# A change to a kernel

A Trainium2 kernel in raw Bass. Each change is traced through the code before it is run; then its result is given, and at the end why.

## The inputs

From the reference program:

~~~python
D_MODEL = 1024
BATCH = 1
SEQ = 512
DEPTH = 1
GMLP_WIDTH = 512
GMLP_GROUPS = 4
GMLP_GROUP_DIM = GMLP_WIDTH // GMLP_GROUPS
CHUNK = 128
ATTN_PATTERNS = ((128, 1), (512, 4), (2048, 16))
N_ATTN_GROUPS = len(ATTN_PATTERNS)
HEADS_PER_GROUP = 4
HEAD_DIM = 128
ATTN_GROUP_WIDTH = HEADS_PER_GROUP * HEAD_DIM
ATTN_WIDTH = N_ATTN_GROUPS * ATTN_GROUP_WIDTH
ROPE_DIM = HEAD_DIM // 4
ROPE_THETA = 500000.0
N_BRANCHES = 2
D_FF = 4 * D_MODEL
D_IN = 2 * GMLP_WIDTH + 3 * ATTN_WIDTH + N_BRANCHES * D_MODEL
NORM_EPS = 1e-6
MASK_VALUE = -1e30
DEPTH_2 = 2
CHUNK_2 = 64
N_MIXERS = 4
N_A = len(range(0, DEPTH_2, N_MIXERS))
N_B = len(range(1, DEPTH_2, N_MIXERS))
N_C = len(range(2, DEPTH_2, N_MIXERS))
N_D = len(range(3, DEPTH_2, N_MIXERS))
EPS = 1e-6
Q_BLOCK = 128
MLA_HEADS = 16
MLA_NOPE = 64
MLA_ROPE = 32
MLA_QK = MLA_NOPE + MLA_ROPE
MLA_V = 64
MLA_Q_RANK = 384
MLA_KV_RANK = 256
ROPE_BASE = 10000.0
ML_HEADS = 4
ML_QK = D_MODEL // 8
ML_V = D_MODEL // 4
def setup_inputs(seed=0):
    out = dict(first_inputs(seed))
    for name, value in second_inputs(seed + 1).items():
        if name != "x":
            out[name + "_2"] = value
    return out
def setup_inputs(seed=0):
    import zlib
    import numpy as np
    out = dict(_drawn_inputs(seed))
    spreads = {}
    factors = {'b_gate': 8.0,
     'ln_v_bias': 4.227,
     'norm_mix_2': 4.472,
     'norm_ffn_2': 3.105,
     'mla_q_norm_2': 8.0,
     'mla_kv_norm_2': 8.0,
     'mla_q_gain_2': 8.0,
     'mla_k_gain_2': 8.0,
     'mlstm_head_norm_2': 8.0}
    for name, (base, spread) in spreads.items():
        noise = np.random.default_rng([zlib.crc32(name.encode()), seed]).standard_normal(out[name].shape)
        drawn = base * np.exp(spread * noise) if base else spread * noise
        out[name] = __import__('jax').numpy.asarray(drawn.astype(out[name].dtype))
    for name, factor in factors.items():
        out[name] = (out[name] * factor).astype(out[name].dtype)
    return out
~~~

## The kernel

This version passes the check below. Parts that the changes do not touch are left out, as marked.

~~~python
from contextlib import ExitStack
import concourse.bass as bass
from concourse import mybir
P = 128
S = 512
D = 1024
NT = S // P
KD = D // P
UC = 2048
GW = 512
NG = 3
NH = 4
DH = 128
# ... lines 14 to 16 left out
MH, MQK, MNOPE, MROPE, MV = 16, 96, 64, 32, 64
QR, KVR = 384, 256
LH, LQK, LV = 4, 128, 256
# ... lines 20 to 30 left out
AX = mybir.AxisListType
MUL, ADD, SUB, MAXOP, BYP = ALU.mult, ALU.add, ALU.subtract, ALU.max, ALU.bypass
class Count:
    def __init__(self, handle):
        self.sem, self.base = handle, 0
    def at(self, n):
        return self.base + n
    def passed(self, n):
        self.base += n
# ... lines 40 to 49 left out
def plan_units(A):
# ... lines 51 to 53 left out
    def add(groups, *views):
        off, pieces = 0, []
# ... lines 56 to 61 left out
    at = {}
# ... lines 63 to 87 left out
        at[name] = len(units)
# ... lines 89 to 91 left out
        at[name] = len(units)
# ... lines 93 to 107 left out
    for hg in range(4):
# ... lines 109 to 114 left out
    hq, hv = LH * LQK, LH * LV
    for h in range(LH):
# ... lines 117 to 125 left out
def build(nc, A, out, stop_after=99):
    with ExitStack() as ctx:
        def sb(name, shape, dt=F32):
            return ctx.enter_context(nc.sbuf_tensor(name, shape, dt))
        def count(name):
            return Count(ctx.enter_context(nc.semaphore(name)))
        units, at = plan_units(A)
        ld_total, groups_total, per = [], [], [0, 0]
        g = 0
        for u, un in enumerate(units):
            per[u % 2] += 16 * len(un.pieces)
            ld_total.append(per[u % 2])
            g += un.groups
            groups_total.append(g)
        RAW = sb("raw_weights", [P, 2, UC])
        WH = sb("weights_hi", [P, 2, UC], F32R)
        WL = sb("weights_lo", [P, 2, UC], F32R)
        NTH = sb("norm_T_hi", [P, KD, S], F32R)
        NTL = sb("norm_T_lo", [P, KD, S], F32R)
        AH = sb("act_T_hi", [P, 8, S], F32R)
        AL = sb("act_T_lo", [P, 8, S], F32R)
        X = sb("residual", [P, NT, D])
        IDENT = sb("ident", [P, P])
# ... lines 149 to 160 stand in the diff
        (C_PRE, C_MLP, C_N0, C_F0, C_N1, C_F1, C_HEAD, C_GATE) = range(8)
        C_MISC, NCOL = 9, 9 * KD + QR // P + KVR // P
        def col(which, k):
            return COLS[:, which, k:k + 1]
        w_ld = [ctx.enter_context(nc.semaphore(f"weights_landed{i}")) for i in range(2)]
# ... lines 166 to 171 stand in the diff
        sq = count("squares_summed")
        ms = count("mean_squares")
        rt = count("roots")
        rs = count("rstd_ready")
        xn = count("normed_tiles")
        tp = count("transposed")
        th = count("T_hi_made")
        tl = count("T_lo_made")
        ev = count("psum_evacuated")
        v1 = count("vector_step")
        resid = count("residual_updated")
        fr = count("relu_made")
        fs = count("square_made")
# ... lines 185 to 188 left out
        ropes = count("roped")
        sc = count("scores_done")
        smk = count("scores_masked")
        smx = count("score_max_ready")
        pex = count("probs_ready")
        ptr = count("probs_transposed")
        pte = count("probs_T_in_sbuf")
        pvd = count("values_done")
        ond = count("heads_normed")
        rcp = count("denominators_inverted")
        otd = count("heads_transposed")
        a1 = count("act_step")
        bcd = count("rows_broadcast")
        def load_unit(sp, u):
            if u >= 2:
                sp.wait_ge(w_lo, u - 1)
            for off, k, n, view in units[u].pieces:
                sp.dma_start(RAW[:, u % 2, off:off + k * n].rearrange("p (k n) -> p k n", k=k),
                             view).then_inc(w_ld[u % 2], 16)
        def split_hi(act, u):
            act.wait_ge(w_ld[u % 2], ld_total[u])
            if u >= 2:
                act.wait_ge(gemm, groups_total[u - 2])
            c = units[u].cols
            act.activation(WH[:, u % 2, 0:c], RAW[:, u % 2, 0:c], ACT.Copy).then_inc(w_hi, 1)
        def split_lo(dve, u):
            dve.wait_ge(w_hi, u + 1)
            c = units[u].cols
            dve.tensor_tensor(WL[:, u % 2, 0:c], RAW[:, u % 2, 0:c],
                              WH[:, u % 2, 0:c].bitcast(F32), SUB).then_inc(w_lo, 1)
# ... lines 219 to 223 left out
        def group_T(pe, u, off, step, kt, bank, srch, srcl, k0=0, width=S):
# ... lines 225 to 229 left out
        def group_N(pe, u, off, step, n, kt, out_ap, t, srch, srcl, k0=0):
            for k in range(kt):
                w = slice(off + k * step, off + k * step + n)
                tt = slice(t * P, t * P + P)
                mm = mm3(pe, out_ap, srch[:, k0 + k, tt], srcl[:, k0 + k, tt],
                         WH[:, u % 2, w], WL[:, u % 2, w], k == 0, k == kt - 1)
            return mm.then_inc(gemm, 1)
# ... lines 237 to 274 left out
        def norm_T(src, which, rms=True):
            XN = SCR[:, 0:NT * D].rearrange("p (t d) -> p t d", t=NT) if rms else src
            ssum, mean, root, rstd = (SM[:, i * NT:i * NT + NT] for i in range(4))
            with nc.Block() as block:
                @block.scalar
                def _(act):
                    if rms:
                        for t in range(NT):
                            act.activation(XN[:, t, :], src[:, t, :], ACT.Square,
                                           accum_out=ssum[:, t:t + 1]).then_inc(sq.sem, 1)
# ... lines 285 to 467 left out
                    def scores(h, t):
                        i = NT * h + t
                        if t == 0:
                            pe.wait_ge(ropes.sem, ropes.at(NG * (h + 1)))
                        if i:
                            pe.wait_ge(pte.sem, pte.at(2 * i))
                            pe.wait_ge(bcd.sem, bcd.at(i))
                        for g in range(NG):
                            lo, hi = key_tiles(g, t)
                            mm = pe.matmul(PS[:, 2 + g, 0:(hi - lo) * P], QK[:, h % 2, g, 0, t * P:t * P + P],
                                           QK[:, h % 2, g, 1, lo * P:hi * P], start=True, stop=True)
                        mm.then_inc(sc.sem, 1)
                    def turn(h, t):
                        i, js = NT * h + t, tiles(t)
                        pe.wait_ge(pex.sem, pex.at(i + 1))
                        for n2 in range(len(js)):
                            mm = pe.transpose(PS[:, 2 + n2 // 4, (n2 % 4) * P:(n2 % 4) * P + P],
                                              SB[:, n2 * P:n2 * P + P], IDENT[:, :])
                            if n2 % 4 == 3 or n2 == len(js) - 1:
                                mm.then_inc(ptr.sem, 1)
                    def values(h, t):
                        i, js = NT * h + t, tiles(t)
                        if t == 0:
                            pe.wait_ge(ev.sem, ev.at(NFILL * (h + 1)))
                        pe.wait_ge(pte.sem, pte.at(2 * i + 2))
                        pe.wait_ge(bcd.sem, bcd.at(i + 1))
                        if i:
                            pe.wait_ge(ond.sem, ond.at(i))
                        for n2, (g, j) in enumerate(js):
                            mm = pe.matmul(PS[:, 5, 0:P], PT[:, n2 * P:n2 * P + P], VN[:, h % 2, j, g * P:g * P + P],
                                           start=n2 == 0, stop=n2 == len(js) - 1)
                        mm.then_inc(pvd.sem, 1)
# ... lines 500 to 757 left out
        def ffn(name, up, down, gain, last=False):
# ... lines 759 to 848 left out
            G = SCR[:, 4096:4096 + D]
            JUNK = SCR[:, 5120:6144]
            ssum, mean, root, rstd = (SM[:, i * NT:i * NT + NT] for i in range(4))
# ... lines 852 to 889 left out
        def mla_down():
            u0 = at["mla_down"]
            gb = groups_total[u0 - 1]
            CQ = SCR[:, 0:1536].rearrange("p (t e) -> p t e", t=NT)
            CKV = SCR[:, 1536:2560].rearrange("p (t e) -> p t e", t=NT)
            KR = SCR[:, 2560:2688].rearrange("p (t e) -> p t e", t=NT)
            JUNK = SCR[:, 5760:8832]
            ssum, mean, root, rstd = (SM[:, i * 8:i * 8 + 8] for i in range(4))
            with nc.Block() as block:
                loads(block, u0, u0 + 3)
                @block.tensor
                def _(pe):
# ... lines 902 to 912 left out
                    for k in range(5):
                        src, kk = (CQ, k) if k < 3 else (CKV, k - 3)
# ... lines 915 to 918 left out
                def _(act):
                    for j in range(3):
                        split_hi(act, u0 + j + 1)
                    for t in range(NT):
                        act.wait_ge(gemm, gb + 16)
                        act.activation(JUNK[:, 384 * t:384 * t + 384], PS[:, t, 0:QR], ACT.Square,
                                       accum_out=ssum[:, t:t + 1]).then_inc(sq.sem, 1)
                        act.activation(JUNK[:, 1536 + 256 * t:1792 + 256 * t], PS[:, 4 + t, 0:KVR], ACT.Square,
                                       accum_out=ssum[:, 4 + t:5 + t]).then_inc(sq.sem, 1)
                    act.wait_ge(ms.sem, ms.at(2))
                    act.activation(root, mean, ACT.Sqrt).then_inc(rt.sem, 1)
                    for k in range(5):
                        act.wait_ge(tp.sem, tp.at(k + 1))
                        act.activation(AH[:, k, :], PS[:, k, :], ACT.Copy, scale=col(C_MISC, k)).then_inc(th.sem, 1)
                @block.vector
                def _(dve):
                    for j in range(3):
                        split_lo(dve, u0 + j + 1)
                    dve.wait_ge(sq.sem, sq.at(8))
                    dve.tensor_scalar(mean[:, 0:4], ssum[:, 0:4], 1.0 / QR, EPS, MUL, ADD).then_inc(ms.sem, 1)
                    dve.tensor_scalar(mean[:, 4:8], ssum[:, 4:8], 1.0 / KVR, EPS, MUL, ADD).then_inc(ms.sem, 1)
                    dve.wait_ge(rt.sem, rt.at(1))
                    dve.reciprocal(rstd, root).then_inc(rs.sem, 1)
                    dve.wait_ge(rs.sem, rs.at(1))
                    for t in range(NT):
                        dve.tensor_scalar(CQ[:, t, :], PS[:, t, 0:QR], rstd[:, t:t + 1], None, MUL).then_inc(xn.sem, 1)
                        dve.tensor_scalar(CKV[:, t, :], PS[:, 4 + t, 0:KVR], rstd[:, 4 + t:5 + t], None, MUL).then_inc(xn.sem, 1)
                        dve.tensor_copy(KR[:, t, :], PS[:, 4 + t, KVR:KVR + MROPE]).then_inc(xn.sem, 1)
                    for k in range(5):
                        dve.wait_ge(th.sem, th.at(k + 1))
                        dve.scalar_tensor_tensor(AL[:, k, :], PS[:, k, :], col(C_MISC, k),
                                                 AH[:, k, :].bitcast(F32), MUL, SUB).then_inc(tl.sem, 1)
            sq.passed(8); ms.passed(2); rt.passed(1); rs.passed(1); xn.passed(12)
            tp.passed(5); th.passed(5); tl.passed(5)
# ... lines 953 to 1129 stand in the diff
            GN = SCR[:, 128:160].rearrange("p (t n) -> p t n", t=NT)
            GI, LF, NB, RA, RNA, RNM, ONE = (SCR[0:LH, 512 + 512 * i:1024 + 512 * i] for i in range(7))
            with nc.Block() as block:
                @block.sync
                def _(sp):
                    sp.dma_start(WR, A["mlstm_w_if_2"][0].rearrange("(k p) n -> p k n", p=P)).then_inc(stage_ld.sem, 16)
                    sp.dma_start(BI, A["mlstm_b_if_2"][0:1, :].to_broadcast([P, 2 * LH])).then_inc(stage_ld.sem, 16)
                    sp.dma_start(SEL[:, :, :], A["c_sel"]).then_inc(stage_ld.sem, 16)
                @block.scalar
                def _(act):
                    act.wait_ge(stage_ld.sem, stage_ld.at(48))
                    act.activation(WFH[:, :], SCR[:, 0:64], ACT.Copy).then_inc(a1.sem, 1)
                    act.wait_ge(v1.sem, v1.at(2))
                    act.activation(GN, GN, ACT.Tanh, scale=1.0 / CAP).then_inc(a1.sem, 1)
                    act.wait_ge(tp.sem, tp.at(2))
                    act.activation(LF, PS[0:LH, 2, :], ACT.Exp, scale=-1.0).then_inc(a1.sem, 1)
                    act.wait_ge(a1.sem, a1.at(3))
                    act.activation(LF, LF, ACT.Ln, bias=1.0).then_inc(a1.sem, 1)
                    act.wait_ge(tp.sem, tp.at(3))
                    act.activation(EM, PS[:, 3, 0:32].rearrange("p (t n) -> p t n", t=NT)[:, :, 4:8], ACT.Exp).then_inc(a1.sem, 1)
                @block.vector
                def _(dve):
                    dve.memset(ONE, 1.0).then_inc(bcd.sem, 1)
                    dve.wait_ge(a1.sem, a1.at(1))
                    dve.tensor_tensor(WFL[:, :], SCR[:, 0:64], WFH[:, :].bitcast(F32), SUB).then_inc(v1.sem, 1)
                    dve.wait_ge(otd.sem, otd.at(1))
                    dve.tensor_tensor(GN, PS[:, 0, 0:32].rearrange("p (t n) -> p t n", t=NT),
                                      BI.unsqueeze(1).to_broadcast([P, NT, 8]), ADD).then_inc(v1.sem, 1)
                    dve.wait_ge(a1.sem, a1.at(2))
                    dve.tensor_scalar(GN, GN, CAP, None, MUL).then_inc(v1.sem, 1)
                    dve.wait_ge(tp.sem, tp.at(2))
                    dve.tensor_copy(GI, PS[0:LH, 1, :]).then_inc(v1.sem, 1)
                    dve.wait_ge(a1.sem, a1.at(4))
                    dve.wait_ge(bcd.sem, bcd.at(1))
# ... lines 1164 to 1195 left out
        def mlstm():
            mlstm_gates()
            u0 = at["mlstm"]
            gb = groups_total[u0 - 1]
            HS = SCR[:, 0:4096].rearrange("p (t e) -> p t e", t=NT)
            OG = SCR[:, 4096:8192].rearrange("p (t e) -> p t e", t=NT)
            QT, KT = SCR[:, 8192:8704], SCR[:, 8704:9216]
            VN = SCR[:, 9216:10240].rearrange("p (t e) -> p t e", t=NT)
            ZB = SCR[:, 10240:11264].rearrange("p (b n) -> p b n", b=2)
            PT = SCR[:, 11264:12288].rearrange("p (b n) -> p b n", b=2)
            JUNK = SCR[:, 8192:12288].rearrange("p (t e) -> p t e", t=NT)
            den, dab, dmx, rden = (SM[:, 200 + 2 * i:202 + 2 * i] for i in range(4))
            ssum, mean, root, rstd = (SM[:, 240 + 16 * i:256 + 16 * i] for i in range(4))
            with nc.Block() as block:
                loads(block, u0, u0 + 12)
                @block.tensor
                def _(pe):
                    for h in range(LH):
# ... lines 1214 to 1228 left out
                        def scores(t):
                            i = NT * h + t
                            w = (t + 1) * P
                            if t >= 2:
                                pe.wait_ge(smk.sem, smk.at(i - 1))
                            pe.matmul(PS[:, i % 2, 0:w], QT[:, t * P:t * P + P], KT[:, 0:w], start=True, stop=True).then_inc(sc.sem, 1)
# ... lines 1235 to 1364 left out
def constants():
# ... lines 1366 to 1369 left out
    delta = j - (MW - S) - i
# ... lines 1371 to 1375 left out
    j = np.arange(S)[None, :] - (S - P)
    cm = np.zeros((P, 2, S), np.float32)
# ... lines 1378 to 1380 left out
    def angles(half, theta, rotary):
# ... lines 1382 to 1384 left out
        return (np.arange(S, dtype=np.float32)[:, None] * inv[None, :]).astype(np.float64)
    a = angles(16, 500000.0, 32)
    cs, sn = np.cos(a).astype(np.float32), np.sin(a).astype(np.float32)
    c["c_cos1"] = np.concatenate([cs.T, cs.T], 0)
    c["c_sin1"] = np.concatenate([-sn.T, sn.T], 0)
    a = angles(16, 10000.0, 0)
    c["c_rope2"] = np.stack([np.cos(a), np.sin(a)], 0).astype(np.float32).reshape(2, NT, P, 16).transpose(2, 0, 1, 3)
    sel = np.zeros((LH, LH, P), np.float32)
    for h in range(LH):
        sel[h, h, :] = 1.0
    c["c_sel"] = sel
    return {k: np.ascontiguousarray(v) for k, v in c.items()}
_INS = ["x", "norm_mix_pre", "w_in", "b_gate", "ln_v_gain", "ln_v_bias", "w_spatial", "b_spatial",
        "w_branch_a", "w_branch_b", "w_out", "norm_mix_post", "norm_mlp_pre", "w_up", "w_down",
        "norm_mlp_post", "norm_mix_2", "norm_ffn_2", "mla_w_dq_2", "mla_q_norm_2", "mla_w_uq_2",
        "mla_w_dkv_2", "mla_kv_norm_2", "mla_w_ukv_2", "mla_q_gain_2", "mla_k_gain_2", "mla_w_o_2",
        "mlstm_w_in_2", "mlstm_w_if_2", "mlstm_b_if_2", "mlstm_head_norm_2", "mlstm_w_o_2",
        "ffn_w1_2", "ffn_w2_2"]
_OUTS = [((1, 512, 1024), "float32")]
STOP = 99
def kernel(**inputs):
    import numpy as _np
    import concourse.bacc as _bacc
    from concourse import mybir as _mybir
    from concourse.bass_utils import run_bass_kernel_spmd as _run
    nc = _bacc.Bacc("TRN2", target_bir_lowering=False, num_devices=1)
    arrays, views = {}, {}
    given = {name: _np.ascontiguousarray(inputs[name]) for name in _INS}
    given.update(constants())
    for name, a in given.items():
        arrays[f"in_{name}_dram"] = a
        views[name] = nc.dram_tensor(f"in_{name}_dram", a.shape, _mybir.dt.from_np(a.dtype), kind="ExternalInput").ap()
    outs = []
    for i, (shape, dtype) in enumerate(_OUTS):
        dt = _mybir.dt.from_np(_np.dtype(dtype))
        outs.append(nc.dram_tensor(f"out_{i}_dram", shape, dt, kind="ExternalOutput").ap())
    build(nc, views, outs[0], STOP)
# ... lines 1422 to 1424 left out
~~~

## The check

Each version is built for the chip and then run in the instruction-level simulator with its race detector on. The run must end, and the outputs must be finite and agree with the reference within bounds. A version can fail by a data race, a semaphore race, a deadlock, NaN or inf, wrong values, a read of memory that it has not written, or a refusal by the build. The simulator fills memory that was never written with NaN and refuses most reads of bytes that still belong to an earlier tile.

## Change 1, to the kernel above

~~~diff
--- before.py
+++ after.py
@@ -149,12 +149,12 @@
         MASK = sb("masks", [P, NG, MW], BF16)
         CM = sb("chunk_masks", [P, 2, S])
         COLS = sb("gain_columns", [P, 10, KD])
-        SCR = sb("scratch", [P, 15360])
+        SCR = sb("scratch", [P, 16384])
         SM = sb("small", [P, 512])
         WFH = sb("gate_weights_hi", [P, 64], F32R)
         WFL = sb("gate_weights_lo", [P, 64], F32R)
-        SEL = sb("head_selectors", [LH, LH, P])
-        AROW = sb("a_rows", [LH, S])
+        SEL = SCR[0:LH, 15360:15872].rearrange("p (h n) -> p h n", h=LH)
+        AROW = SCR[0:LH, 15872:16384]
         EM = SM[:, 400:416].rearrange("p (t h) -> p t h", t=NT)
         NACOL = SM[:, 416:432].rearrange("p (t h) -> p t h", t=NT)
         PS = ctx.enter_context(nc.psum_tensor("psum", [P, 8, 512], F32))
@@ -166,6 +166,7 @@
         w_hi = ctx.enter_context(nc.semaphore("weights_hi_made"))
         w_lo = ctx.enter_context(nc.semaphore("weights_lo_made"))
         gemm = ctx.enter_context(nc.semaphore("gemm_groups_done"))
+        gcol = ctx.enter_context(nc.semaphore("gain_columns_landed"))
         param = count("params_landed")
         stage_ld = count("stage_params_landed")
         c_cast = count("masks_cast")
@@ -953,177 +954,340 @@
         def mla():
             u0 = at["mla"]
             gb = groups_total[u0 - 1]
-            PT = SCR[:, 0:1024].rearrange("p (b n) -> p b n", b=2)
-            ON = SCR[:, 1024:2048].rearrange("p (t e) -> p t e", t=NT)
-            G = SCR[:, 2048:2240].rearrange("p (j e) -> p j e", j=2)
-            ROPE = SCR[:, 2240:2368].rearrange("p (c t f) -> p c t f", c=2, t=NT)
+            NTRI = NT * (NT + 1) // 2
+            PT = SCR[:, 0:NTRI * P]
+            ON = SCR[:, 1280:1792].rearrange("p (t e) -> p t e", t=NT)
+            ROPE = SCR[:, 1792:1920].rearrange("p (c t f) -> p c t f", c=2, t=NT)
+            G = SCR[:, 1920:1984].rearrange("p (j e) -> p j e", j=2)
+            TAB = SCR[:, 1984:2496].rearrange("p (n t f) -> p n t f", n=8, t=NT)
             KR = SCR[:, 2560:2688].rearrange("p (t e) -> p t e", t=NT)
-            QK = SCR[:, 2688:5760].rearrange("p (j t h e) -> p j t h e", j=2, t=NT, h=4)
-            QKR = SCR[:, 2688:5760].rearrange("p (r e) -> p r e", e=MQK)
-            QKJ = SCR[:, 2688:5760].rearrange("p (j r e) -> p j r e", j=2, e=MQK)
-            SQ = SCR[:, 5760:8832]
-            RT = SCR[:, 5760:7808].rearrange("p (n t h f) -> p n t h f", n=8, t=NT, h=4)
-            VN = SCR[:, 8832:9856].rearrange("p (t h e) -> p t h e", t=NT, h=4)
-            QT = SCR[0:MQK, 9856:11904].rearrange("p (h s) -> p h s", h=4)
-            KT = SCR[0:MQK, 11904:13952].rearrange("p (h s) -> p h s", h=4)
-            SB = SCR[:, 13952:14976].rearrange("p (b n) -> p b n", b=2)
+            QKB = SCR[:, 2688:8832].rearrange("p (b n) -> p b n", b=2)
+            QK = SCR[:, 2688:8832].rearrange("p (b j t h e) -> p b j t h e", b=2, j=2, t=NT, h=4)
+            SQ = SCR[:, 8832:10368]
+            RT = SCR[:, 8832:10880].rearrange("p (n t h f) -> p n t h f", n=8, t=NT, h=4)
+            VN = SCR[:, 10880:12928].rearrange("p (b t h e) -> p b t h e", b=2, t=NT, h=4)
+            QT = SCR[0:MQK, 12928:13952].rearrange("p (b s) -> p b s", b=2)
+            KT = SCR[0:MQK, 13952:14976].rearrange("p (b s) -> p b s", b=2)
+            SB = SCR[:, 14976:16256]
             ssum, mean, root, rstd = (SM[:, i * 32:i * 32 + 32] for i in range(4))
-            mx, nm, den, rden = (SM[:, 128 + 2 * i:130 + 2 * i] for i in range(4))
+            mx = SM[:, 128:132]
+            den, rden = (SM[:, 136 + 8 * i:144 + 8 * i].rearrange("p (b t) -> p b t", b=2) for i in range(2))
+            nms = SM[:, 152:160].rearrange("p (b t) -> p b t", b=2)
+            GC = SM[0:MQK, 160:162]
             scale = float(MQK) ** -0.5
+            off = [t * (t + 1) // 2 * P for t in range(NT)]
+            S_AT = {3: (0, 0), 2: (1, 0), 0: (1, 3 * P), 1: (2, 0)}
+            def jobs_at(n):
+                a = [("tr", 0, n + 2)] if n + 2 < MH else []
+                b = [("tr", 1, n + 2)] if n + 2 < MH else []
+                c = []
+                if n % 2 == 0 and n:
+                    b.append(("out", n // 2 - 1))
+                g = {2: (n + 6) // 4, 3: (n + 5) // 4, 0: (n + 4) // 4}.get(n % 4, 0)
+                if 2 <= g < 4:
+                    if n % 4 == 2:
+                        a.append(("q", g, 0))
+                        c.append(("q", g, 1))
+                    elif n % 4 == 3:
+                        a.append(("q", g, 2))
+                        b.append(("q", g, 3))
+                        c += [("kv", g, 0), ("kv", g, 1)]
+                    else:
+                        a += [("kv", g, 2), ("kv", g, 3)]
+                return a, b, c
+            fills = [[(w, g, t) for w in ("q", "kv") for t in range(NT)] for g in range(2)]
+            heads01 = [("tr", j, h) for h in range(2) for j in range(2)]
+            order = fills[0] + fills[1] + heads01
+            for n in range(MH):
+                for slot in jobs_at(n):
+                    order += slot
+            order.append(("out", MH // 2 - 1))
+            idx = {job: m for m, job in enumerate(order)}
+            emptied, turned = [], []
+            e = x = 0
+            for job in order:
+                e += 2 if job[0] == "kv" else 1
+                x += 1 if job[0] in ("tr", "out") else 0
+                emptied.append(e)
+                turned.append(x)
+            def bank(m):
+                return 5 if m % 2 == 0 else 7
+            SPLITS = {1: 4, 2: 5, 5: 6, 6: 7, 10: 8}
             with nc.Block() as block:
                 @block.sync
                 def _(sp):
-                    sp.dma_start(G[:, 0, :], A["mla_q_gain_2"][0:1, :].to_broadcast([P, MQK])).then_inc(stage_ld.sem, 16)
-                    sp.dma_start(G[:, 1, :], A["mla_k_gain_2"][0:1, :].to_broadcast([P, MQK])).then_inc(stage_ld.sem, 16)
                     sp.dma_start(ROPE, A["c_rope2"]).then_inc(stage_ld.sem, 16)
+                    for j, name in enumerate(("mla_q_gain_2", "mla_k_gain_2")):
+                        sp.dma_start(G[:, j, :], A[name][0:1, MNOPE:MQK].to_broadcast([P, MROPE])).then_inc(stage_ld.sem, 16)
+                    sp.wait_ge(v1.sem, v1.at(1))
+                    for j, name in enumerate(("mla_q_gain_2", "mla_k_gain_2")):
+                        sp.dma_start(GC[0:MNOPE, j:j + 1], A[name][0:1, 0:MNOPE].rearrange("o p -> p o")).then_inc(gcol, 16)
                     for u in range(u0, u0 + 8):
                         load_unit(sp, u + 2)
                 @block.tensor
                 def _(pe):
-                    for hg in range(4):
-                        ua = u0 + 2 * hg
-                        if hg:
-                            pe.wait_ge(tl.sem, tl.at(2 * hg))
-                        pe.wait_ge(w_lo, ua + 1)
-                        for t in range(NT):
-                            group_N(pe, ua, 0, 384, 384, 3, PS[:, t, 0:384], t, AH, AL)
-                        pe.wait_ge(w_lo, ua + 2)
-                        for t in range(NT):
-                            group_N(pe, ua + 1, 0, 512, 512, 2, PS[:, 4 + t, :], t, AH, AL, k0=3)
-                        pe.wait_ge(ropes.sem, ropes.at(4 * (hg + 1)))
-                        for j in range(2):
-                            for h in range(4):
-                                for t in range(NT):
-                                    mm = pe.transpose(PS[0:MQK, 4 * j + h, t * P:t * P + P], QK[:, j, t, h, :], IDENT[:, :])
-                                mm.then_inc(tp.sem, 1)
-                        def scores(n):
-                            i, h, t = 16 * hg + n, n // 4, n % 4
-                            if n >= 1:
-                                pe.wait_ge(smk.sem, smk.at(i))
+                    def job(what):
+                        m = idx[what]
+                        if m >= 2:
+                            pe.wait_ge(ev.sem, ev.at(emptied[m - 2]))
+                            if order[m - 2][0] == "out":
+                                pe.wait_ge(tl.sem, tl.at(order[m - 2][1] + 1))
+                        kind = what[0]
+                        if kind == "q":
+                            ua = u0 + 2 * what[1]
+                            pe.wait_ge(w_lo, ua + 1)
+                            group_N(pe, ua, 0, 384, 384, 3, PS[:, bank(m), 0:384], what[2], AH, AL)
+                        elif kind == "kv":
+                            ub = u0 + 2 * what[1] + 1
+                            pe.wait_ge(w_lo, ub + 1)
+                            group_N(pe, ub, 0, 512, 512, 2, PS[:, bank(m), :], what[2], AH, AL, k0=3)
+                        elif kind == "tr":
+                            j, h = what[1:]
+                            pe.wait_ge(ropes.sem, ropes.at(4 * (h // 4 + 1)))
+                            for t in range(NT):
+                                mm = pe.transpose(PS[0:MQK, bank(m), t * P:t * P + P], QK[:, h // 4 % 2, j, t, h % 4, :], IDENT[:, :])
+                            mm.then_inc(tp.sem, 1)
+                        else:
+                            pe.wait_ge(ond.sem, ond.at(2 * what[1] + 2))
+                            for t in range(NT):
+                                mm = pe.transpose(PS[:, bank(m), t * P:t * P + P], ON[:, t, :], IDENT[:, :])
+                            mm.then_inc(tp.sem, 1)
+                    def scores(n):
+                        pe.wait_ge(ev.sem, ev.at(emptied[idx[("tr", 1, n)]]))
+                        if n:
+                            pe.wait_ge(smk.sem, smk.at(4 * n))
+                        for t in S_AT:
+                            b, c = S_AT[t]
                             w = (t + 1) * P
-                            pe.matmul(PS[:, i % 2, 0:w], QT[:, h, t * P:t * P + P], KT[:, h, 0:w],
+                            pe.matmul(PS[:, b, c:c + w], QT[:, n % 2, t * P:t * P + P], KT[:, n % 2, 0:w],
                                       start=True, stop=True).then_inc(sc.sem, 1)
-                        pe.wait_ge(th.sem, th.at(6 * hg + 4))
-                        pe.wait_ge(bcd.sem, bcd.at(4 * hg + 4))
-                        scores(0)
-                        for n in range(16):
-                            i, h, t = 16 * hg + n, n // 4, n % 4
-                            if n < 15:
-                                scores(n + 1)
-                            pe.wait_ge(pex.sem, pex.at(i + 1))
+                    def turn(n):
+                        pe.wait_ge(pex.sem, pex.at(4 * n + 4))
+                        for c in range(3):
+                            q = 3 * n + c
+                            if c == 0 and n:
+                                pe.wait_ge(a1.sem, a1.at(n))
+                            elif c == 1 and n:
+                                pe.wait_ge(pte.sem, pte.at(2 * n))
+                            elif c == 2:
+                                pe.wait_ge(pte.sem, pte.at(2 * n + 1))
+                            for i in range(4 * c, min(4 * c + 4, NTRI)):
+                                mm = pe.transpose(PS[:, 3 + q % 2, (i % 4) * P:(i % 4) * P + P], SB[:, i * P:i * P + P], IDENT[:, :])
+                            mm.then_inc(ptr.sem, 1)
+                    def values(n):
+                        pe.wait_ge(pte.sem, pte.at(2 * n + 2))
+                        pe.wait_ge(a1.sem, a1.at(n + 1))
+                        if n:
+                            pe.wait_ge(ond.sem, ond.at(n))
+                        for t in range(NT):
                             for j in range(t + 1):
-                                mm = pe.transpose(PS[:, 2 + i % 2, j * P:j * P + P], SB[:, i % 2, j * P:j * P + P], IDENT[:, :])
-                            mm.then_inc(ptr.sem, 1)
-                            pe.wait_ge(pte.sem, pte.at(i + 1))
-                            if i >= 2:
-                                pe.wait_ge(ond.sem, ond.at(i - 1))
-                            for j in range(t + 1):
-                                mm = pe.matmul(PS[:, 4 + i % 2, 0:MV], PT[:, i % 2, j * P:j * P + P], VN[:, j, h, :],
-                                               start=j == 0, stop=j == t)
-                            mm.then_inc(pvd.sem, 1)
-                        pe.wait_ge(ond.sem, ond.at(16 * hg + 16))
-                        for q in range(2):
-                            for t in range(NT):
-                                mm = pe.transpose(PS[:, 6 + q, t * P:t * P + P], ON[:, t, q * P:q * P + P], IDENT[:, :])
-                            mm.then_inc(otd.sem, 1)
+                                mm = pe.matmul(PS[:, 6, t * MV:t * MV + MV], PT[:, off[t] + j * P:off[t] + j * P + P],
+                                               VN[:, n // 4 % 2, j, n % 4, :], start=j == 0, stop=j == t)
+                        mm.then_inc(pvd.sem, 1)
+                    for what in fills[0] + fills[1] + heads01:
+                        job(what)
+                    scores(0)
+                    for n in range(MH):
+                        a, b, c = jobs_at(n)
+                        if n + 1 < MH:
+                            scores(n + 1)
+                        for what in a:
+                            job(what)
+                        turn(n)
+                        for what in b:
+                            job(what)
+                        values(n)
+                        for what in c:
+                            job(what)
+                    job(("out", MH // 2 - 1))
                 @block.scalar
                 def _(act):
-                    for hg in range(4):
-                        ua, gg = u0 + 2 * hg, gb + 8 * hg
-                        split_hi(act, ua + 1)
-                        for t in range(NT):
-                            act.wait_ge(gemm, gg + t + 1)
-                            act.activation(QK[:, 0, t, :, :].rearrange("p h e -> p (h e)"), PS[:, t, 0:384], ACT.Copy).then_inc(ev.sem, 1)
-                        split_hi(act, ua + 2)
-                        for t in range(NT):
-                            act.wait_ge(gemm, gg + 4 + t + 1)
-                            kv = PS[:, 4 + t, :].rearrange("p (h e) -> p h e", h=4)
-                            act.activation(QK[:, 1, t, :, 0:MNOPE], kv[:, :, 0:MNOPE], ACT.Copy).then_inc(ev.sem, 1)
-                            act.activation(VN[:, t, :, :], kv[:, :, MNOPE:MNOPE + MV], ACT.Copy).then_inc(ev.sem, 1)
-                        act.wait_ge(xn.sem, xn.at(hg + 1))
-                        act.wait_ge(ev.sem, ev.at(12 * hg + 12))
-                        act.activation(SQ, SCR[:, 2688:5760], ACT.Square).then_inc(sq.sem, 1)
-                        act.wait_ge(ms.sem, ms.at(2 * hg + 2))
+                    def empty(what):
+                        m = idx[what]
+                        src = PS[:, bank(m), :]
+                        if what[0] == "q":
+                            g, t = what[1:]
+                            act.wait_ge(gemm, gb + 8 * g + t + 1)
+                            act.activation(QK[:, g % 2, 0, t, :, :].rearrange("p h e -> p (h e)"), src[:, 0:384], ACT.Copy).then_inc(ev.sem, 1)
+                        elif what[0] == "kv":
+                            g, t = what[1:]
+                            kv = src.rearrange("p (h e) -> p h e", h=4)
+                            act.wait_ge(gemm, gb + 8 * g + 4 + t + 1)
+                            act.activation(QK[:, g % 2, 1, t, :, 0:MNOPE], kv[:, :, 0:MNOPE], ACT.Copy).then_inc(ev.sem, 1)
+                            act.activation(VN[:, g % 2, t, :, :], kv[:, :, MNOPE:MNOPE + MV], ACT.Copy).then_inc(ev.sem, 1)
+                        elif what[0] == "tr":
+                            j, h = what[1:]
+                            act.wait_ge(tp.sem, tp.at(turned[m]))
+                            act.activation((QT, KT)[j][:, h % 2, :], src[0:MQK, :], ACT.Copy, scale=GC[:, j:j + 1]).then_inc(ev.sem, 1)
+                        else:
+                            act.wait_ge(tp.sem, tp.at(turned[m]))
+                            act.activation(NTH[:, what[1], :], src, ACT.Copy).then_inc(ev.sem, 1)
+                    def squares(g, j):
+                        if j:
+                            act.wait_ge(xn.sem, xn.at(g + 1))
+                            act.wait_ge(ms.sem, ms.at(3 * g + 1))
+                        elif g:
+                            act.wait_ge(ropes.sem, ropes.at(4 * g))
+                        act.wait_ge(ev.sem, ev.at(emptied[idx[("kv" if j else "q", g, NT - 1)]]))
+                        act.activation(SQ, QKB[:, g % 2, 1536 * j:1536 * j + 1536], ACT.Square).then_inc(sq.sem, 1)
+                    def roots(g):
+                        act.wait_ge(ms.sem, ms.at(3 * g + 3))
                         act.activation(root, mean, ACT.Sqrt).then_inc(rt.sem, 1)
-                        for h in range(4):
-                            act.wait_ge(tp.sem, tp.at(8 * hg + h + 1))
-                            act.activation(QT[:, h, :], PS[0:MQK, h, :], ACT.Copy).then_inc(th.sem, 1)
-                        for n in range(16):
-                            i, h, t = 16 * hg + n, n // 4, n % 4
+                    def exps(n):
+                        act.wait_ge(smx.sem, smx.at(n + 1))
+                        if n >= 2:
+                            act.wait_ge(rcp.sem, rcp.at(n - 1))
+                        for t in range(NT):
                             w = (t + 1) * P
-                            act.wait_ge(smx.sem, smx.at(i + 1))
-                            if i >= 2:
-                                act.wait_ge(rcp.sem, rcp.at(i - 1))
-                            act.activation(SB[:, i % 2, 0:w], SB[:, i % 2, 0:w], ACT.Exp, bias=nm[:, i % 2:i % 2 + 1],
-                                           scale=scale, accum_out=den[:, i % 2:i % 2 + 1]).then_inc(pex.sem, 1)
-                            if i >= 2:
-                                act.wait_ge(pvd.sem, pvd.at(i - 1))
-                            act.wait_ge(ptr.sem, ptr.at(i + 1))
-                            act.activation(PT[:, i % 2, 0:w], PS[:, 2 + i % 2, 0:w], ACT.Copy).then_inc(pte.sem, 1)
-                        for q in range(2):
-                            act.wait_ge(otd.sem, otd.at(2 * hg + q + 1))
-                            act.activation(NTH[:, 2 * hg + q, :], PS[:, 6 + q, :], ACT.Copy).then_inc(th.sem, 1)
+                            act.activation(SB[:, off[t]:off[t] + w], SB[:, off[t]:off[t] + w], ACT.Exp,
+                                           bias=nms[:, n % 2, t:t + 1], scale=scale,
+                                           accum_out=den[:, n % 2, t:t + 1]).then_inc(pex.sem, 1)
+                    split_hi(act, u0 + 1)
+                    for t in range(NT):
+                        empty(("q", 0, t))
+                    squares(0, 0)
+                    for t in range(NT):
+                        empty(("kv", 0, t))
+                    split_hi(act, u0 + 2)
+                    squares(0, 1)
+                    for t in range(NT):
+                        empty(("q", 1, t))
+                    roots(0)
+                    split_hi(act, u0 + 3)
+                    for t in range(NT):
+                        empty(("kv", 1, t))
+                    act.wait_ge(gcol, 32)
+                    for what in heads01:
+                        empty(what)
+                    exps(0)
+                    squares(1, 0)
+                    for n in range(MH):
+                        a, b, c = jobs_at(n)
+                        g = n // 4 + 1
+                        for what in a:
+                            empty(what)
+                        for k in (0, 2):
+                            act.wait_ge(ptr.sem, ptr.at(3 * n + k + 1))
+                            if n and k == 0:
+                                act.wait_ge(pvd.sem, pvd.at(n))
+                            w = min(4 * k + 4, NTRI)
+                            act.activation(PT[:, 4 * k * P:w * P], PS[:, 3 + (3 * n + k) % 2, 0:(w - 4 * k) * P], ACT.Copy).then_inc(pte.sem, 1)
+                        for what in b:
+                            empty(what)
+                        if n + 1 < MH:
+                            exps(n + 1)
+                        for what in c:
+                            empty(what)
+                        if n % 4 == 0 and g < 4:
+                            squares(g, 1)
+                            roots(g)
+                        if n % 4 == 3 and g + 1 < 4:
+                            squares(g + 1, 0)
+                        if n in SPLITS:
+                            split_hi(act, u0 + SPLITS[n])
+                    empty(("out", MH // 2 - 1))
                 @block.vector
                 def _(dve):
-                    dve.wait_ge(stage_ld.sem, stage_ld.at(48))
-                    for hg in range(4):
-                        ua = u0 + 2 * hg
-                        split_lo(dve, ua + 1)
-                        dve.tensor_copy(QK[:, 1, :, :, MNOPE:MQK], KR.unsqueeze(2).to_broadcast([P, NT, 4, MROPE])).then_inc(xn.sem, 1)
-                        split_lo(dve, ua + 2)
-                        dve.wait_ge(sq.sem, sq.at(hg + 1))
-                        dve.tensor_reduce(ssum, SQ.rearrange("p (r e) -> p r e", e=MQK), AX.X, ADD).then_inc(ms.sem, 1)
-                        dve.wait_ge(ms.sem, ms.at(2 * hg + 1))
+                    def shared_rope(g):
+                        if g >= 2:
+                            dve.wait_ge(tp.sem, tp.at(turned[idx[("tr", 1, 4 * g - 5)]]))
+                        dve.tensor_copy(QK[:, g % 2, 1, :, :, MNOPE:MQK], KR.unsqueeze(2).to_broadcast([P, NT, 4, MROPE])).then_inc(xn.sem, 1)
+                    def sums(g, j):
+                        dve.wait_ge(sq.sem, sq.at(2 * g + j + 1))
+                        dve.tensor_reduce(ssum[:, 16 * j:16 * j + 16], SQ.rearrange("p (r e) -> p r e", e=MQK), AX.X, ADD).then_inc(ms.sem, 1)
+                    def means(g):
+                        dve.wait_ge(ms.sem, ms.at(3 * g + 2))
                         dve.tensor_scalar(mean, ssum, 1.0 / MQK, EPS, MUL, ADD).then_inc(ms.sem, 1)
-                        dve.wait_ge(rt.sem, rt.at(hg + 1))
+                    def norm(g):
+                        dve.wait_ge(rt.sem, rt.at(g + 1))
                         dve.reciprocal(rstd, root).then_inc(rs.sem, 1)
-                        dve.wait_ge(rs.sem, rs.at(hg + 1))
-                        dve.tensor_tensor(QKR, QKR, rstd.unsqueeze(2).to_broadcast([P, 32, MQK]), MUL).then_inc(v1.sem, 1)
-                        dve.wait_ge(v1.sem, v1.at(11 * hg + 1))
+                        dve.wait_ge(rs.sem, rs.at(g + 1))
+                        qk = QKB[:, g % 2, :].rearrange("p (r e) -> p r e", e=MQK)
+                        dve.tensor_tensor(qk, qk, rstd.unsqueeze(2).to_broadcast([P, 32, MQK]), MUL).then_inc(fs.sem, 1)
+                    def rotate(g):
+                        dve.wait_ge(fs.sem, fs.at(g + 1))
                         for j in range(2):
-                            dve.tensor_tensor(QKJ[:, j], QKJ[:, j], G[:, j, :].unsqueeze(1).to_broadcast([P, 16, MQK]), MUL).then_inc(v1.sem, 1)
-                        dve.wait_ge(v1.sem, v1.at(11 * hg + 3))
+                            x1, x2 = QK[:, g % 2, j, :, :, 64:80], QK[:, g % 2, j, :, :, 80:96]
+                            for q, x in enumerate((x1, x2, x2, x1)):
+                                tab = TAB[:, 4 * j + q].unsqueeze(2).to_broadcast([P, NT, 4, 16])
+                                dve.tensor_tensor(RT[:, 4 * j + q], x, tab, MUL).then_inc(fr.sem, 1)
+                        dve.wait_ge(fr.sem, fr.at(8 * g + 8))
                         for j in range(2):
-                            x1, x2 = QK[:, j, :, :, 64:80], QK[:, j, :, :, 80:96]
-                            cs, sn = (ROPE[:, c].unsqueeze(2).to_broadcast([P, NT, 4, 16]) for c in range(2))
-                            for q, (x, c) in enumerate(((x1, cs), (x2, sn), (x2, cs), (x1, sn))):
-                                dve.tensor_tensor(RT[:, 4 * j + q], x, c, MUL).then_inc(v1.sem, 1)
-                        dve.wait_ge(v1.sem, v1.at(11 * hg + 11))
-                        for j in range(2):
-                            x1, x2 = QK[:, j, :, :, 64:80], QK[:, j, :, :, 80:96]
+                            x1, x2 = QK[:, g % 2, j, :, :, 64:80], QK[:, g % 2, j, :, :, 80:96]
                             dve.tensor_tensor(x1, RT[:, 4 * j], RT[:, 4 * j + 1], SUB).then_inc(ropes.sem, 1)
                             dve.tensor_tensor(x2, RT[:, 4 * j + 2], RT[:, 4 * j + 3], ADD).then_inc(ropes.sem, 1)
-                        for h in range(4):
-                            dve.wait_ge(tp.sem, tp.at(8 * hg + 4 + h + 1))
-                            dve.tensor_copy(KT[:, h, :], PS[0:MQK, 4 + h, :]).then_inc(bcd.sem, 1)
-                        def mask(n):
-                            i, h, t = 16 * hg + n, n // 4, n % 4
+                    def mask(n):
+                        if n:
+                            dve.wait_ge(ptr.sem, ptr.at(3 * n))
+                        for t in S_AT:
+                            b, c = S_AT[t]
                             w = (t + 1) * P
-                            dve.wait_ge(sc.sem, sc.at(i + 1))
-                            if i >= 2:
-                                dve.wait_ge(ptr.sem, ptr.at(i - 1))
-                            dve.tensor_tensor_reduce(SB[:, i % 2, 0:w], PS[:, i % 2, 0:w], CM[:, 0, S - w:S], 1.0, -3.0e38,
-                                                     ADD, MAXOP, mx[:, i % 2:i % 2 + 1]).then_inc(smk.sem, 1)
-                            dve.wait_ge(smk.sem, smk.at(i + 1))
-                            dve.tensor_scalar(nm[:, i % 2:i % 2 + 1], mx[:, i % 2:i % 2 + 1], -scale, None, MUL).then_inc(smx.sem, 1)
-                        mask(0)
-                        for n in range(16):
-                            i, h, t = 16 * hg + n, n // 4, n % 4
-                            if n < 15:
-                                mask(n + 1)
-                            dve.wait_ge(pex.sem, pex.at(i + 1))
-                            dve.reciprocal(rden[:, i % 2:i % 2 + 1], den[:, i % 2:i % 2 + 1]).then_inc(rcp.sem, 1)
-                            dve.wait_ge(rcp.sem, rcp.at(i + 1))
-                            dve.wait_ge(pvd.sem, pvd.at(i + 1))
-                            dve.tensor_scalar(ON[:, t, h * MV:h * MV + MV], PS[:, 4 + i % 2, 0:MV], rden[:, i % 2:i % 2 + 1], None,
-                                              MUL).then_inc(ond.sem, 1)
-                        for q in range(2):
-                            dve.wait_ge(th.sem, th.at(6 * hg + 5 + q))
-                            dve.tensor_tensor(NTL[:, 2 * hg + q, :], PS[:, 6 + q, :], NTH[:, 2 * hg + q, :].bitcast(F32), SUB).then_inc(tl.sem, 1)
-            stage_ld.passed(48); tl.passed(8); ropes.passed(16); tp.passed(32); th.passed(24); bcd.passed(16)
-            for s in (smk, sc, pex, ptr, pte, ond, pvd, smx, rcp):
-                s.passed(64)
-            otd.passed(8); ev.passed(48); xn.passed(4); sq.passed(4); ms.passed(8); rt.passed(4); rs.passed(4); v1.passed(44)
+                            dve.wait_ge(sc.sem, sc.at(4 * n + (1, 3, 4)[b]))
+                            dve.tensor_tensor_reduce(SB[:, off[t]:off[t] + w], PS[:, b, c:c + w], CM[:, 0, S - w:S], 1.0, -3.0e38,
+                                                     ADD, MAXOP, mx[:, t:t + 1]).then_inc(smk.sem, 1)
+                        dve.wait_ge(smk.sem, smk.at(4 * n + 4))
+                        dve.tensor_scalar(nms[:, n % 2, :], mx, -scale, None, MUL).then_inc(smx.sem, 1)
+                    def normed(n):
+                        dve.wait_ge(pex.sem, pex.at(4 * n + 4))
+                        dve.reciprocal(rden[:, n % 2, :], den[:, n % 2, :]).then_inc(rcp.sem, 1)
+                        dve.wait_ge(rcp.sem, rcp.at(n + 1))
+                        dve.wait_ge(pvd.sem, pvd.at(n + 1))
+                        dve.tensor_tensor(ON[:, :, n % 2 * MV:n % 2 * MV + MV], PS[:, 6, 0:NT * MV].rearrange("p (t e) -> p t e", t=NT),
+                                          rden[:, n % 2, :].unsqueeze(2).to_broadcast([P, NT, MV]), MUL).then_inc(ond.sem, 1)
+                    def out_lo(pair):
+                        m = idx[("out", pair)]
+                        dve.wait_ge(ev.sem, ev.at(emptied[m]))
+                        dve.tensor_tensor(NTL[:, pair, :], PS[:, bank(m), :], NTH[:, pair, :].bitcast(F32), SUB).then_inc(tl.sem, 1)
+                    dve.memset(GC, 1.0).then_inc(v1.sem, 1)
+                    split_lo(dve, u0 + 1)
+                    shared_rope(0)
+                    shared_rope(1)
+                    dve.wait_ge(stage_ld.sem, stage_ld.at(48))
+                    for j in range(2):
+                        for q, (c, f) in enumerate(((0, 0), (1, 1), (0, 1), (1, 0))):
+                            dve.tensor_tensor(TAB[:, 4 * j + q], ROPE[:, c], G[:, j, 16 * f:16 * f + 16].unsqueeze(1).to_broadcast([P, NT, 16]),
+                                              MUL).then_inc(v1.sem, 1)
+                    sums(0, 0)
+                    split_lo(dve, u0 + 2)
+                    sums(0, 1)
+                    means(0)
+                    norm(0)
+                    split_lo(dve, u0 + 3)
+                    dve.wait_ge(v1.sem, v1.at(9))
+                    rotate(0)
+                    mask(0)
+                    sums(1, 0)
+                    for n in range(MH):
+                        g = n // 4 + 1
+                        dve.wait_ge(ptr.sem, ptr.at(3 * n + 2))
+                        if n:
+                            dve.wait_ge(pvd.sem, pvd.at(n))
+                        dve.tensor_copy(PT[:, 4 * P:8 * P], PS[:, 3 + (3 * n + 1) % 2, :]).then_inc(a1.sem, 1)
+                        if n + 1 < MH:
+                            mask(n + 1)
+                        if n % 4 == 1 and g < 4:
+                            norm(g)
+                        if n % 2 == 0 and n:
+                            out_lo(n // 2 - 1)
+                        normed(n)
+                        if n % 4 == 0 and g < 4:
+                            sums(g, 1)
+                            means(g)
+                        if n % 4 == 1 and g < 4:
+                            rotate(g)
+                        if n % 4 == 3 and g + 1 < 4:
+                            shared_rope(g + 1)
+                            sums(g + 1, 0)
+                        if n in SPLITS:
+                            split_lo(dve, u0 + SPLITS[n])
+                    out_lo(MH // 2 - 1)
+            stage_ld.passed(48); tl.passed(8); ropes.passed(16); tp.passed(turned[-1]); ev.passed(emptied[-1])
+            for s in (smk, sc, pex):
+                s.passed(4 * MH)
+            ptr.passed(3 * MH); pte.passed(2 * MH)
+            for s in (a1, ond, pvd, smx, rcp):
+                s.passed(MH)
+            xn.passed(4); sq.passed(8); ms.passed(12); rt.passed(4); rs.passed(4); v1.passed(9); fs.passed(4); fr.passed(32)
         def mlstm_gates():
             WR = SCR[:, 0:64].rearrange("p (k n) -> p k n", k=KD)
             BI = SCR[:, 64:72]
~~~

### Trace

1. Hunks in order.
 - SCR grows from 15360 to 16384 columns. SEL and AROW become views at SCR 15360:15872 and 15872:16384.
 - A semaphore `gcol` is added.
 - `mla` is rewritten. It has new SCR views, a job list on PSUM banks 5 and 7, scores in banks 0-2, turns in 3 and 4, and values in 6. K and Q gains are split into TAB (rope part) and GC (the rest), and the `passed` totals change.

2. Space. SCR gains 4096 bytes per partition. SEL (4·128·4 = 2048) and AROW (2048) go, and allocations reserve all partitions, so the sum is unchanged.

3. SEL and AROW aliasing. SB is 14976:16256 and covers both. Is SEL live then? `mlstm_gates` loads it by DMA under `stage_ld` in its own later Block. The printed mlstm views end at 12288, so nothing printed there lands on it.

4. View sizes.
 - PT 10·128 = 1280, ON 512, ROPE 128, G 64, TAB 8·64 = 512 ending at 2496, KR 2560:2688 kept from `mla_down`.
 - QKB 6144 = 2·2·4·4·96, and RT 2048 ends at 10880. VN is 2048, QT and KT 1024 each, SB 1280.
 - Only SQ and RT overlap.
 - SM: mx 128:132, den 136:144, rden 144:152, nms 152:160, GC 160:162, all disjoint.

5. GC and TAB. DVE memsets GC to 1.0 (v1 = 1). SP waits `v1.at(1)`, then DMAs rows 0:64 twice into `gcol`, and ScalarE waits for 32, the full total. Rows 64:96 stay 1.0. TAB is built after `stage_ld.at(48)`: three DMAs, ROPE and two G. Its eight writes bring v1 to 9, awaited before `rotate(0)`. The algebra is x1·cos·g0 − x2·sin·g1 and x2·cos·g1 + x1·sin·g0, which is gain followed by rotation.

6. Job order on both engines. The list is q0 (4), kv0 (4), q1, kv1, four head transposes, then slots a, b, c. At n=2: a = tr0 head 4, q(2,0); b = tr1 head 4, out 0; c = q(2,1). ScalarE empties a before its PT copies, b after them, and c after `exps(n+1)`, so the order is the same. The total is ev = 16 + 32 + 32 + 8 = 88, and tp = 40. Job m waits `emptied[m-2]`, the previous user of its bank. After an "out" it also waits tl, so the VectorE read of that bank is covered: at n=3, tr0 of head 5 waits tl 1. gemm order q0, kv0, q1, kv1, q2 matches gb + 8g + t + 1.

7. Scores. Issue order is t = 3, 2, 0, 1: bank 0 (512), bank 1 at 0:384 and 384:512, bank 2 (256). VectorE waits 4n+1, 4n+3, 4n+4, so bank 1 is read only after both its matmuls. `scores(n)` waits smk 4n, so the banks are free. For n=15 that is 60, given by mask(14).

8. Turns. Blocks 0-3, 4-7, 8-9 use bank 3+q%2 with q = 3n+c.
 - n=0: banks 3, 4, 3, the third behind pte 1.
 - n=1: q = 3, 4, 5 gives 4, 3, 4. c=0 waits a1 1 (head 0's bank 4), c=1 waits pte 2 (bank 3), c=2 waits pte 3.
 - n=15: a1 15, pte 30, pte 31.
 PT is rewritten only after pvd n on both writers. The offsets 0, 128, 384, 768 agree between SB, PT and values.

9. Does packing four groups into bank 6 lose sums? Each t group runs to its stop before the next start. The Trainium skill's PSUM page says the first matmul's flag clears bits over the bank and not data, so finished columns survive. `values(n)` waits ond n before overwriting.

10. Buffer turnover by head. QT[h%2] for head n+2 is written after its transpose, which follows scores(n) on TensorE; the TensorE page states matmuls complete in order. VN[0] for group 2 is filled by kv(2,0), issued in c at n=3 after values(3). QK[0] is refilled from n=2, after head 3 was turned at n=1. `shared_rope(2)` at n=3 waits tp of ("tr",1,3).

11. SQ against RT. `squares(1,0)` waits ropes 4, so rotate(0) has read RT. `squares(g,1)` waits ms 3g+1, the sum of the first half. rotate(1) follows means(1), which waits ms 5. ms: g=0 gives 1, 2, 3, and g=1 gives 4, 5, 6; total 12. squares(2,0) at n=3 waits ropes 8, from n=1. The rows of ssum are 16j + (t, h), matching QKB's 32 rows.

12. Same-engine VectorE dependencies. `norm` waits rs, `rotate` waits fs and fr 8g+8, `mask` waits smk 4n+4, `normed` waits rcp. mx is rewritten in mask(n+1) after ptr 3n+3, which implies pex and so smx n+1. rden[n%2] at n follows pvd n, and values(n-1) waited ond n-1, so the use at n-2 is closed. ON: out_lo(n/2−1) precedes normed(n) for even n and waits ev of that transpose, so ON has been read. nms[n%2] is rewritten after turn(n−1), which is behind exps(n−1).

13. Can the engines block one another at the start? ScalarE does split_hi(u0+1), q0, squares(0,0). VectorE's split_lo(u0+1) comes first, so TensorE can run kv0. VectorE's sums(0,0) precedes split_lo(u0+2); squares(0,0) is ahead of split_hi(u0+2), so no cycle. roots(0) needs means(0), which needs sums(0,1) of squares(0,1), earlier. split_lo(u0+3) follows norm(0) and feeds kv1. Then rotate(0) feeds the head transposes, scores(0) and mask(0), and exps(0) precedes squares(1,0), wanted by sums(1,0).

14. Middle and last trips. n=4: VectorE copies PT, masks 5, out_lo(1), normed(4), sums(2,1); ScalarE after exps(5) does squares(2,1) with kv(2,3) emptied in a, then roots(2). norm(2) at n=5 needs rt 3, and rotate(2) there precedes head 8's transpose at n=6, which waits ropes 12. Weights: unit u0+4 splits at n=1 with q1 done, for q(2,0) at n=2; u0+5 at n=2 for kv at n=3; u0+6 at 5, u0+7 at 6, u0+8 at 10. n=15: no further scores; the final out waits ond 16, then out_lo(7), tl 8.

15. Totals. sq 8, ms 12, ropes 16, fr 32, fs 4, xn 4, ptr 48, pte 32, stage_ld 48, v1 9 agree with `passed`. otd, th and bcd get no increments in `mla` now and none are passed.

16. Operands. The new `scale=GC[:, j:j+1]` is a per-partition [96,1] operand beside a 96-partition source. `ON` reads one PSUM input and one SBUF input. No GpSimd or DMA touches PSUM.

17. Weighing. No suspicion led to a fault. The riskiest new access is the overwriting of SQ by RT and back, closed by `act.wait_ge(ropes.sem, ropes.at(4 * g))` and the ms waits. Residual doubt rests on left-out uses of SEL and AROW. The forecast is a pass.

Verdict before the run: it passes the check (chance of passing: 87 in 100).

### Result

The version passed the check.

## Why change 1 passed

A near version failed with a semaphore race:

~~~text
SemaphoreRace: DVE (I-7689) waits for semaphore $106 stage_params_landed >= 336, which can be met by SP (I-6190) (incremented it to 304), SP (I-6191) (incremented it to 320), SP (I-6192) (incremented it to 336) and also by SP (I-6192) (incremented it to 336), SP (I-6194) (incremented it to 352), SP (I-6195) (incremented it to 368): on hardware the wait may pass after either.
~~~

From that version to this one (the hunks that bear on the fault; 3 others are left out):

~~~diff
--- before.py
+++ after.py
@@ -167,4 +167,5 @@
         w_lo = ctx.enter_context(nc.semaphore("weights_lo_made"))
         gemm = ctx.enter_context(nc.semaphore("gemm_groups_done"))
+        gcol = ctx.enter_context(nc.semaphore("gain_columns_landed"))
         param = count("params_landed")
         stage_ld = count("stage_params_landed")
@@ -1021,5 +1022,5 @@
                     sp.wait_ge(v1.sem, v1.at(1))
                     for j, name in enumerate(("mla_q_gain_2", "mla_k_gain_2")):
-                        sp.dma_start(GC[0:MNOPE, j:j + 1], A[name][0:1, 0:MNOPE].rearrange("o p -> p o")).then_inc(stage_ld.sem, 16)
+                        sp.dma_start(GC[0:MNOPE, j:j + 1], A[name][0:1, 0:MNOPE].rearrange("o p -> p o")).then_inc(gcol, 16)
                     for u in range(u0, u0 + 8):
                         load_unit(sp, u + 2)
@@ -1156,5 +1157,5 @@
                     for t in range(NT):
                         empty(("kv", 1, t))
-                    act.wait_ge(stage_ld.sem, stage_ld.at(80))
+                    act.wait_ge(gcol, 32)
                     for what in heads01:
                         empty(what)
@@ -1281,5 +1282,5 @@
                             split_lo(dve, u0 + SPLITS[n])
                     out_lo(MH // 2 - 1)
-            stage_ld.passed(80); tl.passed(8); ropes.passed(16); tp.passed(turned[-1]); ev.passed(emptied[-1])
+            stage_ld.passed(48); tl.passed(8); ropes.passed(16); tp.passed(turned[-1]); ev.passed(emptied[-1])
             for s in (smk, sc, pex):
                 s.passed(4 * MH)
~~~

The place that could most easily have broken is the counting of small parameter DMAs. DVE builds `TAB` from `ROPE` and `G` behind `dve.wait_ge(stage_ld.sem, stage_ld.at(48))`, which must mean that the three DMAs of `ROPE` and `G` have landed.

In the near version the two `GC` DMAs incremented `stage_ld` as well. The message's wait for 336 is `at(48)`, so the base was 288. I-6190 to I-6192 bring the count to 336. I-6194 and I-6195, the `GC` pair, bring it to 368, so their increments could stand in for those of `ROPE` or `G`. `sp.wait_ge(v1.sem, v1.at(1))` does not prevent this: it orders the issue of the pair behind the memset, not behind the landing of the first three.

Here the pair does `.then_inc(gcol, 16)`, ScalarE waits `act.wait_ge(gcol, 32)`, and `stage_ld.passed(48)` matches. Within this stage each count is waited for at its full total, so no other increment can meet either wait.

The rule comes from the message ("the wait may pass after either"). The Trainium skill's DMA page agrees: DMAs in flight that share a semaphore can meet a wait early, and one queue does not order completions. The near version on a chip is not run.

The trace in hindsight. The forecast was right. Step 5 decided it: it counts three DMAs for `stage_ld.at(48)` and two for `gcol`, "the full total". It did not ask whether the `GC` DMAs could fill the other wait, which is the risk the near run shows; step 17 ranked the reuse of SQ by RT as riskiest instead.

Step 3 is false in "covers both": `SB` is 14976:16256, so it covers `SEL` whole but only 384 of the 512 columns of `AROW`, 15872:16256. The aliasing still closes for `SEL`, whose DMA is issued in `mlstm_gates`.

Steps 3 and 17 left the unprinted uses of `SEL` and `AROW` open; the pass settles these for the simulator only.

To carry over. When a change adds DMAs beside others that a wait counts, check that every DMA on that semaphore is included in the awaited total, is ordered after the wait or after the increments that the wait counts, or has a semaphore of its own; a wait before the later issue on something that does not itself follow their landing, like the memset here, does not show that the earlier DMAs have landed.
